# A change to a kernel

A Trainium2 kernel in raw Bass for eight cores. Each change is traced through the code before it is run; then its result is given, and at the end why.

## The inputs

From the reference program:

~~~python
D_MODEL = 1024
BATCH = 8
SEQ = 2048
DEPTH = 4
N_MIXERS = 2
CONV_WIDTH = 3
ML_HEADS = 4
ML_V_DIM = D_MODEL // ML_HEADS
ML_QK_DIM = ML_V_DIM // 2
ML_QK_W = ML_HEADS * ML_QK_DIM
ML_V_W = ML_HEADS * ML_V_DIM
ML_IN_W = 2 * ML_QK_W + 2 * ML_V_W + 2 * ML_HEADS
ML_CHUNK = 64
GATE_SOFTCAP = 15.0
D_FF = ((8 * D_MODEL // 3 + 127) // 128) * 128
EPS = 1e-6
kernel_name = "hybrid_shortconv_mlstm_convffn_adaln"
def setup_inputs(seed: int = 0) -> dict:
    key = jax.random.key(seed)
    ks = jax.random.split(key, 24)
    n_sc = (DEPTH + 1) // 2
    n_ml = DEPTH // 2
    d = D_MODEL
    f32 = jnp.float32
    nrm = lambda k, shape, s: jax.random.normal(k, shape, f32) * s
    return {
        "x": nrm(ks[0], (BATCH, SEQ, d), 1.0),
        "c": nrm(ks[1], (BATCH, d), 1.0),
        "ada_w": nrm(ks[2], (DEPTH, d, 6 * d), 0.2 * d ** -0.5),
        "ada_b": nrm(ks[3], (DEPTH, 6 * d), 0.02),
        "norm_mix_g": 1.0 + nrm(ks[4], (DEPTH, d), 0.05),
        "norm_ffn_g": 1.0 + nrm(ks[5], (DEPTH, d), 0.05),
        "sc_w_in": nrm(ks[6], (n_sc, d, 3 * d), d ** -0.5),
        "sc_conv_w": nrm(ks[7], (n_sc, CONV_WIDTH, d), CONV_WIDTH ** -0.5),
        "sc_w_out": nrm(ks[8], (n_sc, d, d), d ** -0.5),
        "ml_w_in": nrm(ks[9], (n_ml, d, ML_IN_W), d ** -0.5),
        "ml_b_i": nrm(ks[10], (n_ml, ML_HEADS), 0.1),
        "ml_b_f": jnp.linspace(3.0, 6.0, ML_HEADS, dtype=f32)[None, :] + nrm(ks[11], (n_ml, ML_HEADS), 0.1),
        "ml_norm_g": 1.0 + nrm(ks[12], (n_ml, ML_V_W), 0.05),
        "ml_w_out": nrm(ks[13], (n_ml, ML_V_W, d), ML_V_W ** -0.5),
        "ffn_w_up": nrm(ks[14], (DEPTH, d, 2 * D_FF), d ** -0.5),
        "ffn_conv_w": nrm(ks[15], (DEPTH, CONV_WIDTH, 2 * D_FF), CONV_WIDTH ** -0.5),
        "ffn_conv_b": nrm(ks[16], (DEPTH, 2 * D_FF), 0.02),
        "ffn_w_down": nrm(ks[17], (DEPTH, D_FF, d), D_FF ** -0.5),
        "final_norm_g": 1.0 + nrm(ks[18], (d,), 0.05),
    }
~~~

## The kernel

This version passes the check below. Parts that the changes do not touch are left out, as marked.

~~~python
import numpy as np
from contextlib import ExitStack
import concourse.bass as bass
import concourse.mybir as mybir
from concourse.bass_utils import run_bass_kernel_spmd
F32 = mybir.dt.float32
BF16 = mybir.dt.bfloat16
AF = mybir.ActivationFunctionType
ALU = mybir.AluOpType
DT_SIZE = {F32: 4, BF16: 2}
D = 1024
T = 2048
DEPTH = 4
DFF = 2816
NUP = 2 * DFF // 128
NCH = 8
HALF = 1024
TT = 512
NS = 4
EPS = 1e-6
HEADS = 4
DV = 256
DK = 128
VA = DV + 1
KVW = 512 + HEADS * VA
ML_IN = 3080
PL = 320
P_ADAB, P_NMG, P_NFG, P_MIX, P_FCW, P_FCB = 0, 48, 56, 64, 136, 268
P_C = DEPTH * PL
P_FNG = P_C + 8
NP_COLS = P_FNG + 8
def _isap(v):
    return hasattr(v, "tensor") and hasattr(v, "ap")
def _is_dram(ap):
    return "DRAM" in str(ap.space).upper()
def _is_psum(ap):
    return "PSUM" in str(ap.space).upper()
# ... lines 38 to 53 left out
        hi = sum((c - 1) * abs(s) for s, c in free) + 1
# ... lines 55 to 65 left out
class Sched:
    ENGS = ("pe", "dve", "act", "pool", "sp")
    def __init__(self, nc, es):
        self.nc = nc
        self.es = es
        self.semobj = {e: es.enter_context(nc.semaphore("s_" + e)) for e in self.ENGS}
        self.cnt = {e: 0 for e in self.ENGS}
        self.ops = {e: [] for e in self.ENGS}
        self.seen = {e: {} for e in self.ENGS}
        self.mem = {}
        self.dmacnt = {}
        self.nops = 0
    def dma_sem(self, name):
        self.semobj[name] = self.es.enter_context(self.nc.semaphore(name))
        self.dmacnt[name] = 0
        return name
    def _access(self, name, lo, hi, write, tok, deps):
        ivs = self.mem.get(name)
        if ivs is None:
# ... lines 85 to 119 left out
        self.mem[name] = merged
    def op(self, eng, fn, reads=(), writes=(), mark=True, dma=None, extra_deps=()):
        if dma is not None:
            self.dmacnt[dma] += 16
# ... lines 124 to 150 left out
        for k, v in deps.items():
# ... lines 152 to 159 left out
            self.seen[eng][k] = v
            waits.append((k, v))
        self.ops[eng].append((waits, fn, tok if (mark or dma is not None) else None))
        self.nops += 1
        return tok
    def wait_only(self, eng, toks):
        waits = []
        for k, v in toks:
            if self.seen[eng].get(k, 0) < v:
                self.seen[eng][k] = v
                waits.append((k, v))
        self.ops[eng].append((waits, None, None))
    def act(self, out, in_, func, **kw):
        reads = [in_] + [v for k, v in kw.items() if _isap(v) and k != "accum_out"]
        writes = [out] + ([kw["accum_out"]] if "accum_out" in kw else [])
        return self.op("act", lambda e: e.activation(out=out, in_=in_, func=func, **kw), reads, writes)
    def tt(self, out, in0, in1, op):
        return self.op("dve", lambda e: e.tensor_tensor(out=out, in0=in0, in1=in1, op=op), [in0, in1], [out])
    def tt_pool(self, out, in0, in1, op):
        return self.op("pool", lambda e: e.tensor_tensor(out=out, in0=in0, in1=in1, op=op), [in0, in1], [out])
    def copy_pool(self, out, in_):
        return self.op("pool", lambda e: e.tensor_copy(out=out, in_=in_), [in_], [out])
    def stt(self, out, in0, scalar, in1, op0, op1):
        reads = [in0, in1] + ([scalar] if _isap(scalar) else [])
        return self.op("dve", lambda e: e.scalar_tensor_tensor(out=out, in0=in0, scalar=scalar, in1=in1, op0=op0, op1=op1),
                       reads, [out])
    def ts(self, out, in0, s1, s2, op0, op1=None):
        reads = [in0] + [s for s in (s1, s2) if _isap(s)]
        if op1 is None:
            return self.op("dve", lambda e: e.tensor_scalar(out=out, in0=in0, scalar1=s1, scalar2=None, op0=op0), reads, [out])
        return self.op("dve", lambda e: e.tensor_scalar(out=out, in0=in0, scalar1=s1, scalar2=s2, op0=op0, op1=op1), reads, [out])
    def copy(self, out, in_):
        return self.op("dve", lambda e: e.tensor_copy(out=out, in_=in_), [in_], [out])
    def memset(self, ap, val, writes=None):
        return self.op("dve", lambda e: e.memset(ap, val), [], [ap] if writes is None else writes)
    def recip(self, out, in_):
        return self.op("dve", lambda e: e.reciprocal(out=out, in_=in_), [in_], [out])
    def mm(self, out, lhsT, rhs, start, stop, mark):
        return self.op("pe", lambda e: e.matmul(out, lhsT=lhsT, rhs=rhs, start=start, stop=stop),
                       [lhsT, rhs], [out], mark=mark)
    def group(self, out, lhs_list, rhs_list):
        n = len(lhs_list)
        for k in range(n):
            self.mm(out, lhs_list[k], rhs_list[k], k == 0, k == n - 1, k == n - 1)
    def transpose(self, out, in_, ident):
        return self.op("pe", lambda e: e.transpose(out, in_, ident), [in_, ident], [out])
    def dma(self, eng, out, in_, sem, writes=None):
        w = writes if writes is not None else ([] if _is_dram(out) else [out])
        r = [] if _is_dram(in_) else [in_]
        return self.op(eng, lambda e: e.dma_start(out=out, in_=in_), r, w, dma=sem)
# ... lines 210 to 212 left out
        def mk(engname):
            def body(e):
                for waits, fn, tok in me.ops[engname]:
                    for k, v in waits:
                        e.wait_ge(me.semobj[k], v)
                    if fn is None:
                        continue
                    ins = fn(e)
                    if tok is not None:
                        ins.then_inc(me.semobj[tok[0]], 16 if tok[0] in me.dmacnt else 1)
            return body
# ... lines 224 to 230 left out
def build_program(layer_ids, final_norm=True):
    nl = len(layer_ids)
    sc_layers = [l for l in layer_ids if l % 2 == 0]
    ml_layers = [l for l in layer_ids if l % 2 == 1]
    nc = bass.Bass("TRN2", target_bir_lowering=False)
    dr = {}
    dr["xT"] = nc.dram_tensor("xT", [D, T], F32, kind="ExternalInput").ap()
    dr["params"] = nc.dram_tensor("params", [128, NP_COLS], F32, kind="ExternalInput").ap()
    dr["consts"] = nc.dram_tensor("consts", [128, 512], F32, kind="ExternalInput").ap()
    dr["ada_w"] = nc.dram_tensor("ada_w", [nl, D, 6 * D], F32, kind="ExternalInput").ap()
    dr["ffn_w_up"] = nc.dram_tensor("ffn_w_up", [nl, D, 2 * DFF], F32, kind="ExternalInput").ap()
    dr["ffn_w_down"] = nc.dram_tensor("ffn_w_down", [nl, DFF, D], F32, kind="ExternalInput").ap()
    if sc_layers:
        dr["sc_w_in"] = nc.dram_tensor("sc_w_in", [len(sc_layers), D, 3 * D], F32, kind="ExternalInput").ap()
        dr["sc_w_out"] = nc.dram_tensor("sc_w_out", [len(sc_layers), D, D], F32, kind="ExternalInput").ap()
    if ml_layers:
        dr["ml_w_in"] = nc.dram_tensor("ml_w_in", [len(ml_layers), D, ML_IN], F32, kind="ExternalInput").ap()
        dr["ml_w_out"] = nc.dram_tensor("ml_w_out", [len(ml_layers), D, D], F32, kind="ExternalInput").ap()
    yT = nc.dram_tensor("yT", [D, T], F32, kind="ExternalOutput").ap()
    with ExitStack() as es:
        S = Sched(nc, es)
        def sb(name, shape, dt):
            return es.enter_context(nc.sbuf_tensor(name, shape, dt))
        x_sb = sb("x_sb", [128, NCH, T], F32)
        h_sb = sb("h_sb", [128, NCH, HALF], BF16)
        act_sb = sb("act_sb", [128, 22 * HALF], BF16)
        ybuf = sb("ybuf", [128, 8192], BF16)
        tmpU = sb("tmpU", [128, 2 * 4 * 1026], BF16)
        ring = sb("ring", [128, NS, NCH, 512], BF16)
        params = sb("params_sb", [128, NP_COLS], F32)
        consts = sb("consts_sb", [128, 512], F32)
        ident_bf = sb("ident_bf", [128, 128], BF16)
        ones_bf = sb("ones_bf", [128, 128], BF16)
        tri_bf = sb("tri_bf", [128, 128], BF16)
        mods = sb("mods", [128, 2, 48], F32)
        condT = sb("condT", [128, NCH], BF16)
        halo_pr = sb("halo_pr", [128, NCH, 2], BF16)
        halo_u = sb("halo_u", [128, NUP, 2], BF16)
        C32 = sb("C32", [128, HEADS, VA], F32)
        Cbf = sb("Cbf", [128, HEADS, VA], BF16)
        ps = es.enter_context(nc.psum_tensor("ps", [128, 8, 512], F32))
        ident_f = consts[:, 0:128]
        tri_f = consts[:, 128:256]
        posmask_f = consts[:, 256:384]
        ones_f = consts[:, 384:512]
        def view(t, boff, shape, dt):
            n = 1
            for s in shape:
                n *= s
            nb = n * DT_SIZE[dt]
            a = t[:, boff // 2:(boff + nb) // 2]
            if dt != BF16:
                a = a.bitcast(dt)
            if len(shape) == 1:
                return a
            names = " ".join("d%d" % i for i in range(len(shape)))
            kw = {"d%d" % i: shape[i] for i in range(len(shape) - 1)}
            return a.rearrange("p (%s) -> p %s" % (names, names), **kw)
        actv = view(act_sb, 0, [22, HALF], BF16)
        U = [view(tmpU, i * 8208, [4, 1026], BF16) for i in range(2)]
        rs_v = view(tmpU, 0, [2, 512], F32)
        tmpn_v = view(tmpU, 4096, [2, 512], F32)
        accv = view(ybuf, 0, [4, 1024], BF16)
        accg = view(ybuf, 8192, [4, 1024], BF16)
        yb_sc = view(ybuf, 0, [NCH, HALF], BF16)
        yb_ml = view(ybuf, 0, [8, 8, 128], BF16)
        sc_gc = view(act_sb, 0, [4, 1024], BF16)
        sc_pr = view(act_sb, 8192, [4, 1026], BF16)
        sc_cv = view(act_sb, 16400, [4, 1024], BF16)
        kv = view(act_sb, 0, [8, KVW], BF16)
        kvv = kv[:, :, 512:].rearrange("p c (h v) -> p c h v", h=HEADS)
        so_v = view(act_sb, 8 * KVW * 2, [2, 512], BF16)
        o_ = [0]
        def carve(shape, dt):
            n = 1
            for s in shape:
                n *= s
            nb = (n * DT_SIZE[dt] + 3) // 4 * 4
            v = view(tmpU, o_[0], shape, dt)
            o_[0] += nb
            return v
        G1 = carve([64], F32)
        TH = carve([64], F32)
# ... lines 314 to 317 left out
        EX = carve([8, 16], F32)
        AT = carve([2, HEADS, 128], BF16)
        KW = carve([2, HEADS, 128], BF16)
        HH = carve([3, HEADS, DV], BF16)
        DN = carve([8, 4], F32)
        RR = carve([8, 4], F32)
        SSQ = carve([8, 4], F32)
        SQ = carve([8, 4], F32)
        JUNK = carve([HEADS, DV], BF16)
        NUM = view(act_sb, 8 * KVW * 2 + 2048, [8, HEADS, VA], BF16)
        assert o_[0] <= 2 * 8208, o_[0]
        ring_sem = [S.dma_sem("ring%d" % i) for i in range(NS)]
        ld_sem = [S.dma_sem("ld%d" % i) for i in range(NCH)]
        misc_sem = S.dma_sem("ldmisc")
        misc2_sem = S.dma_sem("ldmisc2")
        st_sem = S.dma_sem("st")
        S.dma("sp", params[:, :], dr["params"], misc_sem)
        S.dma("sp", consts[:, :], dr["consts"], misc2_sem)
        xTv = dr["xT"].rearrange("(c p) t -> p c t", p=128)
        for c in range(NCH):
            S.dma("sp", x_sb[:, c, :], xTv[:, c, :], ld_sem[c])
        S.copy(ident_bf[:, :], ident_f)
        S.copy(ones_bf[:, :], ones_f)
        S.copy(tri_bf[:, :], tri_f)
        S.act(condT[:, :], params[:, P_C:P_C + 8], AF.Silu)
        blocks = []
        state = {"issued": 0, "consumed": 0}
        def issue_next():
            i = state["issued"]
            src, kc, ncols = blocks[i]
            s = i % NS
            S.dma("pool", ring[:, s, 0:kc, 0:ncols], src, ring_sem[s], writes=[ring[:, s, :, :]])
            state["issued"] += 1
        def wblock(w_ap, r0, nrows, c0, ncols):
            src = w_ap[r0:r0 + nrows, c0:c0 + ncols].rearrange("(kc p) n -> p kc n", p=128)
            blocks.append((src, nrows // 128, ncols))
            return len(blocks) - 1
        def use_block(bi, hold=0):
            assert bi == state["consumed"], (bi, state["consumed"])
            while state["issued"] < min(len(blocks), bi + NS - hold):
                issue_next()
            state["consumed"] += 1
            return ring[:, bi % NS, :, :]
        def done_block(bi):
            while state["issued"] < min(len(blocks), bi + 1 + NS):
                issue_next()
        bank_rr = [0]
        BANKS = (0, 1, 2, 3, 5, 6, 7)
        def next_bank():
            b = BANKS[bank_rr[0]]
            bank_rr[0] = (bank_rr[0] + 1) % len(BANKS)
            return ps[:, b, :]
        def pcol(col):
            return params[:, col:col + 1]
        def wchunks(slot, m, nk=NCH):
            return [slot[:, k, m * 128:(m + 1) * 128] for k in range(nk)]
        def hcols(sl):
            return [h_sb[:, k, sl] for k in range(NCH)]
        def ada_parts(li):
            l = layer_ids[li]
            slot_l = l % 2
            pb = l * PL
            psa = ps[:, 4, 448:496]
            def reg(j):
                return wblock(dr["ada_w"][li], 0, D, j * 512, 512)
            def consume(j, bi):
                slot = use_block(bi)
                for m in range(4):
                    q = 4 * j + m
                    S.group(psa[:, q:q + 1], wchunks(slot, m), [condT[:, k:k + 1] for k in range(NCH)])
                done_block(bi)
            def finalize():
                md = mods[:, slot_l, :]
                S.tt(md, psa, params[:, pb + P_ADAB:pb + P_ADAB + 48], ALU.add)
                for (o_sc, o_g, pg) in ((8, 16, P_NMG), (32, 40, P_NFG)):
                    a_sc = mods[:, slot_l, o_sc:o_sc + 8]
                    a_g = mods[:, slot_l, o_g:o_g + 8]
                    S.stt(a_sc, a_sc, 1.0, params[:, pb + pg:pb + pg + 8], ALU.add, ALU.mult)
                    S.ts(a_g, a_g, 1.0, None, ALU.add)
            return reg, consume, finalize
        def ada_phase(li):
            reg, consume, finalize = ada_parts(li)
            bis = [reg(j) for j in range(12)]
            def run():
                for j, bi in enumerate(bis):
                    consume(j, bi)
                finalize()
            return run
        def rstd_tile(rsv, tok_cols, sq_dst_fn):
            for c in range(NCH):
                S.act(sq_dst_fn(c), x_sb[:, c, tok_cols], AF.Square)
            pn = next_bank()
            S.group(pn, [ones_bf[:, :]] * NCH, [sq_dst_fn(c) for c in range(NCH)])
            S.act(rsv, pn, AF.Sqrt, scale=1.0 / D, bias=eps_col)
            S.recip(rsv, rsv)
        def norm_steps(hf, gm_ap, sh_ap):
            steps = []
            for t2 in range(2):
                tok = slice(hf * HALF + t2 * TT, hf * HALF + (t2 + 1) * TT)
                hs = slice(t2 * TT, (t2 + 1) * TT)
                rsv = rs_v[:, t2, :]
                def s1(tok=tok, hs=hs):
                    for c in range(NCH):
                        S.act(h_sb[:, c, hs], x_sb[:, c, tok], AF.Square)
                def s2(hs=hs, rsv=rsv):
                    pn = next_bank()
                    S.group(pn, [ones_bf[:, :]] * NCH, [h_sb[:, c, hs] for c in range(NCH)])
                    S.act(rsv, pn, AF.Sqrt, scale=1.0 / D, bias=eps_col)
                    S.recip(rsv, rsv)
                def s3(tok=tok, hs=hs, rsv=rsv):
                    for c in range(NCH):
                        tn = tmpn_v[:, c % 2, :]
                        S.stt(tn, x_sb[:, c, tok], gm_ap[:, c:c + 1], rsv, ALU.mult, ALU.mult)
                        S.act(h_sb[:, c, hs], tn, AF.Identity, bias=sh_ap[:, c:c + 1], scale=1.0)
                steps += [s1, s2, s3]
            return steps
        def norm_phase(hf, gm_ap, sh_ap):
            for st in norm_steps(hf, gm_ap, sh_ap):
                st()
        def xupdate(pb_ap, mc, hf, t2, gate_ap):
            tok = slice(hf * HALF + t2 * TT, hf * HALF + (t2 + 1) * TT)
            xs = x_sb[:, mc, tok]
            S.stt(xs, pb_ap, gate_ap[:, mc:mc + 1], xs, ALU.mult, ALU.add)
        def conv3(dst, src, o, w_cols, bias_col):
            w0, w1, w2 = w_cols
            if bias_col is None:
                S.ts(dst, src[:, o + 2:o + 2 + TT], w2, None, ALU.mult)
            else:
                S.ts(dst, src[:, o + 2:o + 2 + TT], w2, bias_col, ALU.mult, ALU.add)
            S.stt(dst, src[:, o + 1:o + 1 + TT], w1, dst, ALU.mult, ALU.add)
            S.stt(dst, src[:, o:o + TT], w0, dst, ALU.mult, ALU.add)
        def halo_in(dst2, halo_ap, hf):
            if hf == 0:
                S.memset(dst2, 0.0)
            else:
                S.copy(dst2, halo_ap)
        def outproj(wo, hf, md, rhs_fn):
            gate = md[:, 16:24]
            n2 = norm_steps(hf, md[:, 32:40], md[:, 24:32])
            slots = [use_block(bi, hold=i) for i, bi in enumerate(wo)]
            def groups(t2, cg):
                for m in range(4):
                    mc = 4 * cg + m
                    pb_ap = next_bank()
                    S.group(pb_ap, wchunks(slots[cg], m), [rhs_fn(k, t2) for k in range(NCH)])
                    xupdate(pb_ap, mc, hf, t2, gate)
            groups(0, 0)
            groups(0, 1)
            n2[0]()
            groups(1, 0)
            n2[1]()
            groups(1, 1)
            for bi in wo:
                done_block(bi)
            n2[2]()
            n2[3]()
            n2[4]()
            n2[5]()
        def shortconv_phase(li, hf, md):
            l = layer_ids[li]
            j = sc_layers.index(l)
            pb = l * PL
            w_in = dr["sc_w_in"][j]
            seq = []
            for i in range(2):
                seq.append(("gc", i, wblock(w_in, 0, D, D + 512 * i, 512)))
                seq.append(("u", i, wblock(w_in, 0, D, 2 * D + 512 * i, 512)))
                seq.append(("gb", i, wblock(w_in, 0, D, 512 * i, 512)))
            wo = [wblock(dr["sc_w_out"][j], 0, D, 512 * cg, 512) for cg in range(2)]
            def run():
                for kind, i, bi in seq:
                    slot = use_block(bi)
                    for m in range(4):
                        f = 4 * i + m
                        if kind == "u":
                            halo_in(sc_pr[:, m, 0:2], halo_pr[:, f, :], hf)
                        for t2 in range(2):
                            hs = slice(t2 * TT, (t2 + 1) * TT)
                            pb_ap = next_bank()
                            S.group(pb_ap, wchunks(slot, m), hcols(hs))
                            if kind == "gc":
                                S.act(sc_gc[:, m, hs], pb_ap, AF.Copy)
                            elif kind == "u":
                                S.tt(sc_pr[:, m, 2 + t2 * TT:2 + (t2 + 1) * TT], pb_ap, sc_gc[:, m, hs], ALU.mult)
                                wc = [pcol(pb + P_MIX + jj * 8 + f) for jj in range(3)]
                                conv3(sc_cv[:, m, hs], sc_pr[:, m, :], t2 * TT, wc, None)
                                if t2 == 1:
                                    S.copy(halo_pr[:, f, :], sc_pr[:, m, 1024:1026])
                            else:
                                S.tt(yb_sc[:, f, hs], pb_ap, sc_cv[:, m, hs], ALU.mult)
                    done_block(bi)
                outproj(wo, hf, md, lambda k, t2: yb_sc[:, k, t2 * TT:(t2 + 1) * TT])
            return run
        def ffn_phase(li, hf, md, ada_li=None, next_norm=None):
            l = layer_ids[li]
            pb = l * PL
            w_up = dr["ffn_w_up"][li]
            w_dn = dr["ffn_w_down"][li]
            seq = []
            ada = ada_parts(ada_li[0]) if ada_li is not None else None
            for i in range(6):
                ncols = 512 if i < 5 else 256
                aj = ada_li[1] + 2 * i if (ada and i < 3) else None
                seq.append(("v", i, ncols, wblock(w_up, 0, D, DFF + 512 * i, ncols), aj, ada[0](aj) if aj is not None else None))
                aj2 = ada_li[1] + 2 * i + 1 if (ada and i < 3) else None
                seq.append(("g", i, ncols, wblock(w_up, 0, D, 512 * i, ncols), aj2, ada[0](aj2) if aj2 is not None else None))
            dseq = []
            for cg in range(2):
                for kb in range(3):
                    nk = 8 if kb < 2 else 6
                    dseq.append((cg, kb, nk, wblock(w_dn, kb * 1024, nk * 128, cg * 512, 512)))
            def run():
                for si, (kind, i, ncols, bi, aj, abi) in enumerate(seq):
                    slot = use_block(bi)
                    Ub = U[0] if kind == "v" else U[1]
                    for m in range(ncols // 128):
                        jj = 4 * i + m
                        q = jj + (22 if kind == "v" else 0)
                        halo_in(Ub[:, m, 0:2], halo_u[:, q, :], hf)
                        w0, w1, w2 = [pcol(pb + P_FCW + t * NUP + q) for t in range(3)]
                        bc = pcol(pb + P_FCB + q)
                        accs = []
                        for t2 in range(2):
                            hs = slice(t2 * TT, (t2 + 1) * TT)
                            pb_ap = next_bank()
                            S.group(pb_ap, wchunks(slot, m), hcols(hs))
                            S.act(Ub[:, m, 2 + t2 * TT:2 + (t2 + 1) * TT], pb_ap, AF.Copy)
                            acc = (accv if kind == "v" else accg)[:, m, hs]
                            if kind == "v":
                                S.act(acc, pb_ap, AF.Identity, scale=w2, bias=bc)
                            accs.append(acc)
                        if kind == "g":
                            for t2 in range(2):
                                o = t2 * TT
                                S.ts(accs[t2], Ub[:, m, o + 2:o + 2 + TT], w2, bc, ALU.mult, ALU.add)
                        for t2 in range(2):
                            o = t2 * TT
                            S.stt(accs[t2], Ub[:, m, o + 1:o + 1 + TT], w1, accs[t2], ALU.mult, ALU.add)
                        for t2 in range(2):
                            o = t2 * TT
                            S.stt(accs[t2], Ub[:, m, o:o + TT], w0, accs[t2], ALU.mult, ALU.add)
                        S.copy_pool(halo_u[:, q, :], Ub[:, m, 1024:1026])
                        if kind == "g":
                            for t2 in range(2):
                                S.act(accs[t2], accs[t2], AF.Silu)
                            for t2 in range(2):
                                hs = slice(t2 * TT, (t2 + 1) * TT)
                                S.tt_pool(actv[:, jj, hs], accs[t2], accv[:, m, hs], ALU.mult)
                    done_block(bi)
                    if abi is not None:
                        ada[1](aj, abi)
                if ada and ada_li[2]:
                    ada[2]()
                gate = md[:, 40:48]
                side = norm_steps(*next_norm) if next_norm is not None else []
                for di, (cg, kb, nk, bi) in enumerate(dseq):
                    slot = use_block(bi)
                    for m in range(4):
                        mc = 4 * cg + m
                        for t2 in range(2):
                            hs = slice(t2 * TT, (t2 + 1) * TT)
                            pb_ap = next_bank()
                            S.group(pb_ap, wchunks(slot, m, nk), [actv[:, kb * 8 + k, hs] for k in range(nk)])
                            xupdate(pb_ap, mc, hf, t2, gate)
                    done_block(bi)
                    if di < len(side):
                        side[di]()
            return run
        def mlstm_phase(li, hf, md):
            l = layer_ids[li]
            j = ml_layers.index(l)
            pb = l * PL
            w_in = dr["ml_w_in"][j]
            b_g = wblock(w_in, 0, D, 3072, 8)
            b_q = wblock(w_in, 0, D, 0, 512)
            b_k = wblock(w_in, 0, D, 512, 512)
            b_v = [wblock(w_in, 0, D, 1024 + 512 * i, 512) for i in range(2)]
            b_o = [wblock(w_in, 0, D, 2048 + 512 * i, 512) for i in range(2)]
            wo = [wblock(dr["ml_w_out"][j], 0, D, 512 * cg, 512) for cg in range(2)]
            def run():
                if hf == 0:
                    S.memset(C32[:, :, :], 0.0)
                    S.memset(Cbf[:, :, :], 0.0)
                S.memset(kvv[:, :, :, DV:VA], 1.0, writes=[kv[:, :, 512:]])
                slot = use_block(b_g)
                pg = ps[:, 4, 384:448]
                for c8 in range(8):
                    S.group(pg[:, c8 * 8:(c8 + 1) * 8], hcols(slice(c8 * 128, (c8 + 1) * 128)),
                            [slot[:, k, 0:8] for k in range(NCH)])
                done_block(b_g)
                S.tt(G1, pg, params[:, pb + P_MIX + 8:pb + P_MIX + 72], ALU.add)
                S.act(TH, G1, AF.Tanh, scale=1.0 / 15.0)
                th3 = TH.rearrange("p (c g) -> p c g", c=8)
                S.ts(IGt, th3[:, :, 0:4], 15.0, None, ALU.mult)
                S.act(E4, th3[:, :, 4:8], AF.Exp, scale=-15.0)
                S.act(Lp, E4, AF.Ln, bias=one_col, scale=1.0)
                for which, bi in (("q", b_q), ("k", b_k)):
                    slot = use_block(bi)
                    for m in range(HEADS):
                        for t2 in range(2):
                            hs = slice(t2 * TT, (t2 + 1) * TT)
                            pb_ap = next_bank()
                            S.group(pb_ap, wchunks(slot, m), hcols(hs))
                            d_ = yb_ml[:, t2 * 4:(t2 + 1) * 4, (m if which == "q" else 4 + m), :]
                            src = pb_ap.rearrange("p (a b) -> p a b", a=4)
# ... lines 623 to 685 left out
                for c8 in range(8):
                    hb = c8 % 3
                    for h in range(HEADS):
                        S.ts(HH[:, hb, h, :], NUM[:, c8, h, 0:DV], RR[:, c8, h:h + 1], None, ALU.mult)
                    pTb = ps[:, (5, 6, 7)[c8 % 3], :].bitcast(BF16).rearrange("p (h j t) -> p h j t", h=HEADS, j=2)
                    for h in range(HEADS):
                        for jj in range(2):
                            S.transpose(pTb[:, h, jj, :], HH[:, hb, h, jj * 128:(jj + 1) * 128], ident_bf[:, :])
                    on_act = (c8 % 3 == 2)
                    for h in range(HEADS):
                        for jj in range(2):
                            gcol = pcol(pb + P_MIX + 2 * h + jj)
                            if on_act:
                                S.act(yb_ml[:, c8, 2 * h + jj, :], pTb[:, h, jj, :], AF.Copy, scale=gcol)
                            else:
                                S.ts(yb_ml[:, c8, 2 * h + jj, :], pTb[:, h, jj, :], gcol, None, ALU.mult)
                for i, bi in enumerate(b_o):
                    slot = use_block(bi)
                    for m in range(4):
                        f = 4 * i + m
                        for t2 in range(2):
                            hs = slice(t2 * TT, (t2 + 1) * TT)
                            pb_ap = next_bank()
                            S.group(pb_ap, wchunks(slot, m), hcols(hs))
                            so = so_v[:, t2, :]
                            S.act(so, pb_ap, AF.Sigmoid)
                            d_ = yb_ml[:, t2 * 4:(t2 + 1) * 4, f, :]
                            S.tt(d_, d_, so.rearrange("p (a b) -> p a b", a=4), ALU.mult)
                    done_block(bi)
                outproj(wo, hf, md, lambda k, t2: yb_ml[:, t2 * 4:(t2 + 1) * 4, k, :])
            return run
        eps_col = sb("eps_col", [128, 1], F32)
        one_col = sb("one_col", [128, 1], F32)
        S.memset(eps_col[:, :], EPS)
        S.memset(one_col[:, :], 1.0)
        eps_col = eps_col[:, :]
        one_col = one_col[:, :]
        sequence = [ada_phase(0)]
        for li, l in enumerate(layer_ids):
            md = mods[:, l % 2, :]
            for hf in range(2):
                if li == 0 and hf == 0:
                    sequence.append(("norm", hf, md[:, 8:16], md[:, 0:8]))
                if l % 2 == 0:
                    sequence.append(shortconv_phase(li, hf, md))
                else:
                    sequence.append(mlstm_phase(li, hf, md))
                if hf == 0:
                    nn = (1, md[:, 8:16], md[:, 0:8])
                elif li + 1 < nl:
                    md2 = mods[:, layer_ids[li + 1] % 2, :]
                    nn = (0, md2[:, 8:16], md2[:, 0:8])
                else:
                    nn = None
                sequence.append(ffn_phase(li, hf, md, ada_li=((li + 1, 6 * hf, hf == 1) if li + 1 < nl else None), next_norm=nn))
        for item in sequence:
            if isinstance(item, tuple):
                norm_phase(item[1], item[2], item[3])
            else:
                item()
        yTv = yT.rearrange("(c p) t -> p c t", p=128)
        if final_norm:
            fg = params[:, P_FNG:P_FNG + 8]
            for tt in range(4):
                tok = slice(tt * TT, (tt + 1) * TT)
                rsv = rs_v[:, tt % 2, :]
                rstd_tile(rsv, tok, lambda c: h_sb[:, c, 0:TT])
                for c in range(NCH):
                    xs = x_sb[:, c, tok]
                    S.stt(xs, xs, fg[:, c:c + 1], rsv, ALU.mult, ALU.mult)
        tok_last = None
        for c in range(NCH):
            tok_last = S.dma("sp", yTv[:, c, :], x_sb[:, c, :], st_sem)
        S.wait_only("sp", [tok_last])
        S.emit()
        nc._sched_stats = S.stats
    return nc
def _consts():
    c = np.zeros((128, 512), np.float32)
    c[:, 0:128] = np.eye(128, dtype=np.float32)
    j = np.arange(128)[:, None]
    t = np.arange(128)[None, :]
    c[:, 128:256] = (j <= t).astype(np.float32)
    c[:, 256:384] = np.where(j <= t, 0.0, 30000.0)
    c[:, 384:512] = 1.0
    return c
def _chunked(v):
    v = np.asarray(v, np.float32)
    return np.ascontiguousarray(v.reshape(-1, 128).T)
def _params_for_core(b, inp):
    P = np.zeros((128, NP_COLS), np.float32)
    for l in range(DEPTH):
        pb = l * PL
# ... lines 779 to 785 left out
        else:
            P[:, pb + P_MIX:pb + P_MIX + 8] = _chunked(inp["ml_norm_g"][j])
            bif = np.concatenate([np.asarray(inp["ml_b_i"][j], np.float32), np.asarray(inp["ml_b_f"][j], np.float32)])
            P[:, pb + P_MIX + 8:pb + P_MIX + 72] = np.tile(bif, 8)[None, :]
# ... lines 790 to 795 left out
_PROG_CACHE = {}
def _get_prog(layer_ids, final_norm):
    key = (tuple(layer_ids), final_norm)
    if key not in _PROG_CACHE:
        _PROG_CACHE[key] = build_program(list(layer_ids), final_norm)
    return _PROG_CACHE[key]
# ... lines 802 to 826 left out
LAUNCH_GROUPS = [[0, 1, 2, 3]]
def kernel(**inputs):
    inp = {k: np.asarray(v) for k, v in inputs.items()}
    x = inp["x"].astype(np.float32, copy=False)
    consts = _consts()
    params_list = [_params_for_core(b, inp) for b in range(8)]
    xT_list = [np.ascontiguousarray(x[b].T) for b in range(8)]
    for gi, grp in enumerate(LAUNCH_GROUPS):
        xT_list = _launch(grp, gi == len(LAUNCH_GROUPS) - 1, xT_list, inp, params_list, consts)
    out = np.stack([np.ascontiguousarray(xT_list[b].T) for b in range(8)], axis=0)
    return out.astype(np.float32, copy=False)
~~~

## The check

Each version is built for the chip and then run in the instruction-level simulator with its race detector on. The run must end, and the outputs must be finite and agree with the reference within bounds. A version can fail by a data race, a semaphore race, a deadlock, NaN or inf, wrong values, a read of memory that it has not written, or a refusal by the build. The simulator fills memory that was never written with NaN and refuses most reads of bytes that still belong to an earlier tile. The race detector takes semaphore waits and drains, with what follows from them, as order. Queue order serves between TensorE's matmuls and transposes, except in the row-tile case below; on another engine it does not order a compute instruction's write after an earlier compute instruction's read, whatever the distance. It also counts as data races, when nothing orders them, two engines on one PSUM bank and 32-partition quadrant, reads included; two matmuls from different row tiles of one tiling mode into one bank and quadrant; and two Pool instructions in which different Q7 cores both read or both write the same 16 partitions, the cores being counted from each operand's start partition. A wait on an engine's compute instruction covers its earlier compute instructions. Most reads of SBUF or PSUM bytes last written under another tensor's name are refused, padding included.

## Change 1, to the kernel above

~~~diff
--- before.py
+++ after.py
@@ -265,10 +265,12 @@
         mods = sb("mods", [128, 2, 48], F32)
         condT = sb("condT", [128, NCH], BF16)
         halo_pr = sb("halo_pr", [128, NCH, 2], BF16)
-        halo_u = sb("halo_u", [128, NUP, 2], BF16)
+        halo_u = sb("halo_u", [128, 2, NUP], F32)
+        corr_u = sb("corr_u", [128, NUP, 2], F32)
         C32 = sb("C32", [128, HEADS, VA], F32)
         Cbf = sb("Cbf", [128, HEADS, VA], BF16)
         ps = es.enter_context(nc.psum_tensor("ps", [128, 8, 512], F32))
+        psf = ps[:, :, :].rearrange("p b n -> p (b n)")
         ident_f = consts[:, 0:128]
         tri_f = consts[:, 128:256]
         posmask_f = consts[:, 256:384]
@@ -287,7 +289,6 @@
             kw = {"d%d" % i: shape[i] for i in range(len(shape) - 1)}
             return a.rearrange("p (%s) -> p %s" % (names, names), **kw)
         actv = view(act_sb, 0, [22, HALF], BF16)
-        U = [view(tmpU, i * 8208, [4, 1026], BF16) for i in range(2)]
         rs_v = view(tmpU, 0, [2, 512], F32)
         tmpn_v = view(tmpU, 4096, [2, 512], F32)
         accv = view(ybuf, 0, [4, 1024], BF16)
@@ -327,15 +328,17 @@
         NUM = view(act_sb, 8 * KVW * 2 + 2048, [8, HEADS, VA], BF16)
         assert o_[0] <= 2 * 8208, o_[0]
         ring_sem = [S.dma_sem("ring%d" % i) for i in range(NS)]
-        ld_sem = [S.dma_sem("ld%d" % i) for i in range(NCH)]
+        ld_sem = [S.dma_sem("ld%d" % i) for i in range(2 * NCH)]
         misc_sem = S.dma_sem("ldmisc")
         misc2_sem = S.dma_sem("ldmisc2")
         st_sem = S.dma_sem("st")
         S.dma("sp", params[:, :], dr["params"], misc_sem)
         S.dma("sp", consts[:, :], dr["consts"], misc2_sem)
         xTv = dr["xT"].rearrange("(c p) t -> p c t", p=128)
-        for c in range(NCH):
-            S.dma("sp", x_sb[:, c, :], xTv[:, c, :], ld_sem[c])
+        for hf in range(2):
+            for c in range(NCH):
+                hs = slice(hf * HALF, (hf + 1) * HALF)
+                S.dma("sp", x_sb[:, c, hs], xTv[:, c, hs], ld_sem[2 * c + hf])
         S.copy(ident_bf[:, :], ident_f)
         S.copy(ones_bf[:, :], ones_f)
         S.copy(tri_bf[:, :], tri_f)
@@ -363,6 +366,12 @@
                 issue_next()
         bank_rr = [0]
         BANKS = (0, 1, 2, 3, 5, 6, 7)
+        PAIRS = (0, 2, 6)
+        pair_rr = [0]
+        def next_pair():
+            b = PAIRS[pair_rr[0]]
+            pair_rr[0] = (pair_rr[0] + 1) % len(PAIRS)
+            return b
         def next_bank():
             b = BANKS[bank_rr[0]]
             bank_rr[0] = (bank_rr[0] + 1) % len(BANKS)
@@ -386,22 +395,24 @@
                     q = 4 * j + m
                     S.group(psa[:, q:q + 1], wchunks(slot, m), [condT[:, k:k + 1] for k in range(NCH)])
                 done_block(bi)
-            def finalize():
-                md = mods[:, slot_l, :]
-                S.tt(md, psa, params[:, pb + P_ADAB:pb + P_ADAB + 48], ALU.add)
+            def finalize(lo, hi):
+                md = mods[:, slot_l, lo:hi]
+                S.tt(md, psa[:, lo:hi], params[:, pb + P_ADAB + lo:pb + P_ADAB + hi], ALU.add)
                 for (o_sc, o_g, pg) in ((8, 16, P_NMG), (32, 40, P_NFG)):
                     a_sc = mods[:, slot_l, o_sc:o_sc + 8]
                     a_g = mods[:, slot_l, o_g:o_g + 8]
-                    S.stt(a_sc, a_sc, 1.0, params[:, pb + pg:pb + pg + 8], ALU.add, ALU.mult)
-                    S.ts(a_g, a_g, 1.0, None, ALU.add)
+                    if lo <= o_sc < hi:
+                        S.stt(a_sc, a_sc, 1.0, params[:, pb + pg:pb + pg + 8], ALU.add, ALU.mult)
+                    if lo <= o_g < hi:
+                        S.ts(a_g, a_g, 1.0, None, ALU.add)
             return reg, consume, finalize
-        def ada_phase(li):
-            reg, consume, finalize = ada_parts(li)
-            bis = [reg(j) for j in range(12)]
+        ada0 = ada_parts(0)
+        def ada_head():
+            bis = [ada0[0](j) for j in range(4)]
             def run():
                 for j, bi in enumerate(bis):
-                    consume(j, bi)
-                finalize()
+                    ada0[1](j, bi)
+                ada0[2](0, 16)
             return run
         def rstd_tile(rsv, tok_cols, sq_dst_fn):
             for c in range(NCH):
@@ -479,13 +490,15 @@
             pb = l * PL
             w_in = dr["sc_w_in"][j]
             seq = []
+            first = li == 0 and hf == 0
             for i in range(2):
-                seq.append(("gc", i, wblock(w_in, 0, D, D + 512 * i, 512)))
-                seq.append(("u", i, wblock(w_in, 0, D, 2 * D + 512 * i, 512)))
-                seq.append(("gb", i, wblock(w_in, 0, D, 512 * i, 512)))
+                for n, (kind, c0) in enumerate((("gc", D), ("u", 2 * D), ("gb", 0))):
+                    bi = wblock(w_in, 0, D, c0 + 512 * i, 512)
+                    aj = 4 + 3 * i + n if first else None
+                    seq.append((kind, i, bi, aj, ada0[0](aj) if first else None))
             wo = [wblock(dr["sc_w_out"][j], 0, D, 512 * cg, 512) for cg in range(2)]
             def run():
-                for kind, i, bi in seq:
+                for kind, i, bi, aj, abi in seq:
                     slot = use_block(bi)
                     for m in range(4):
                         f = 4 * i + m
@@ -506,6 +519,10 @@
                             else:
                                 S.tt(yb_sc[:, f, hs], pb_ap, sc_cv[:, m, hs], ALU.mult)
                     done_block(bi)
+                    if abi is not None:
+                        ada0[1](aj, abi)
+                if first:
+                    ada0[2](16, 40)
                 outproj(wo, hf, md, lambda k, t2: yb_sc[:, k, t2 * TT:(t2 + 1) * TT])
             return run
         def ffn_phase(li, hf, md, ada_li=None, next_norm=None):
@@ -513,64 +530,84 @@
             pb = l * PL
             w_up = dr["ffn_w_up"][li]
             w_dn = dr["ffn_w_down"][li]
+            todo = []
+            if li == 0 and hf == 0:
+                todo += [(ada0, 10), (ada0, 11)]
+            if ada_li is not None:
+                ada = ada_parts(ada_li[0])
+                todo += [(ada, ada_li[1] + n) for n in range(6)]
+            every = 2 if len(todo) > 6 else 3
             seq = []
-            ada = ada_parts(ada_li[0]) if ada_li is not None else None
+            nblk = [0]
+            def with_ada(entry):
+                nblk[0] += 1
+                extra = None
+                if nblk[0] % every == 0 and todo:
+                    a, aj = todo.pop(0)
+                    extra = (a, aj, a[0](aj))
+                seq.append((entry, extra))
             for i in range(6):
                 ncols = 512 if i < 5 else 256
-                aj = ada_li[1] + 2 * i if (ada and i < 3) else None
-                seq.append(("v", i, ncols, wblock(w_up, 0, D, DFF + 512 * i, ncols), aj, ada[0](aj) if aj is not None else None))
-                aj2 = ada_li[1] + 2 * i + 1 if (ada and i < 3) else None
-                seq.append(("g", i, ncols, wblock(w_up, 0, D, 512 * i, ncols), aj2, ada[0](aj2) if aj2 is not None else None))
-            dseq = []
+                with_ada(("v", i, ncols, wblock(w_up, 0, D, DFF + 512 * i, ncols)))
+                with_ada(("g", i, ncols, wblock(w_up, 0, D, 512 * i, ncols)))
+            nup = len(seq)
             for cg in range(2):
                 for kb in range(3):
                     nk = 8 if kb < 2 else 6
-                    dseq.append((cg, kb, nk, wblock(w_dn, kb * 1024, nk * 128, cg * 512, 512)))
+                    with_ada((cg, kb, nk, wblock(w_dn, kb * 1024, nk * 128, cg * 512, 512)))
+            assert not todo
+            def ada_step(extra):
+                if extra is None:
+                    return
+                a, aj, abi = extra
+                a[1](aj, abi)
+                if a is ada0:
+                    if aj == 11:
+                        a[2](40, 48)
+                elif aj == 11:
+                    a[2](0, 48)
             def run():
-                for si, (kind, i, ncols, bi, aj, abi) in enumerate(seq):
+                wcol = [params[:, pb + P_FCW + t * NUP:pb + P_FCW + (t + 1) * NUP] for t in range(3)]
+                if hf == 1:
+                    S.tt(corr_u[:, :, 0], halo_u[:, 0, :], wcol[0], ALU.mult)
+                    S.tt(corr_u[:, :, 1], halo_u[:, 1, :], wcol[1], ALU.mult)
+                    S.tt(corr_u[:, :, 0], corr_u[:, :, 0], corr_u[:, :, 1], ALU.add)
+                    S.tt(corr_u[:, :, 1], halo_u[:, 1, :], wcol[0], ALU.mult)
+                pend = []
+                def flush():
+                    while pend:
+                        acc, av, jj = pend.pop(0)
+                        S.act(acc, acc, AF.Silu)
+                        S.tt_pool(actv[:, jj, :], acc, av, ALU.mult)
+                for (kind, i, ncols, bi), extra in seq[:nup]:
                     slot = use_block(bi)
-                    Ub = U[0] if kind == "v" else U[1]
                     for m in range(ncols // 128):
                         jj = 4 * i + m
                         q = jj + (22 if kind == "v" else 0)
-                        halo_in(Ub[:, m, 0:2], halo_u[:, q, :], hf)
                         w0, w1, w2 = [pcol(pb + P_FCW + t * NUP + q) for t in range(3)]
                         bc = pcol(pb + P_FCB + q)
-                        accs = []
+                        pr = next_pair()
                         for t2 in range(2):
                             hs = slice(t2 * TT, (t2 + 1) * TT)
-                            pb_ap = next_bank()
-                            S.group(pb_ap, wchunks(slot, m), hcols(hs))
-                            S.act(Ub[:, m, 2 + t2 * TT:2 + (t2 + 1) * TT], pb_ap, AF.Copy)
-                            acc = (accv if kind == "v" else accg)[:, m, hs]
-                            if kind == "v":
-                                S.act(acc, pb_ap, AF.Identity, scale=w2, bias=bc)
-                            accs.append(acc)
+                            S.group(ps[:, pr + t2, :], wchunks(slot, m), hcols(hs))
+                        acc = (accv if kind == "v" else accg)[:, m, :]
+                        o = pr * 512
+                        S.act(acc, psf[:, o:o + 1024], AF.Identity, scale=w2, bias=bc)
+                        if hf == 0:
+                            S.act(halo_u[:, :, q], psf[:, o + 1022:o + 1024], AF.Copy)
+                        flush()
+                        S.stt(acc[:, 1:1024], psf[:, o:o + 1023], w1, acc[:, 1:1024], ALU.mult, ALU.add)
+                        S.stt(acc[:, 2:1024], psf[:, o:o + 1022], w0, acc[:, 2:1024], ALU.mult, ALU.add)
+                        if hf == 1:
+                            S.tt(acc[:, 0:2], acc[:, 0:2], corr_u[:, q, :], ALU.add)
                         if kind == "g":
-                            for t2 in range(2):
-                                o = t2 * TT
-                                S.ts(accs[t2], Ub[:, m, o + 2:o + 2 + TT], w2, bc, ALU.mult, ALU.add)
-                        for t2 in range(2):
-                            o = t2 * TT
-                            S.stt(accs[t2], Ub[:, m, o + 1:o + 1 + TT], w1, accs[t2], ALU.mult, ALU.add)
-                        for t2 in range(2):
-                            o = t2 * TT
-                            S.stt(accs[t2], Ub[:, m, o:o + TT], w0, accs[t2], ALU.mult, ALU.add)
-                        S.copy_pool(halo_u[:, q, :], Ub[:, m, 1024:1026])
-                        if kind == "g":
-                            for t2 in range(2):
-                                S.act(accs[t2], accs[t2], AF.Silu)
-                            for t2 in range(2):
-                                hs = slice(t2 * TT, (t2 + 1) * TT)
-                                S.tt_pool(actv[:, jj, hs], accs[t2], accv[:, m, hs], ALU.mult)
+                            pend.append((acc, accv[:, m, :], jj))
                     done_block(bi)
-                    if abi is not None:
-                        ada[1](aj, abi)
-                if ada and ada_li[2]:
-                    ada[2]()
+                    ada_step(extra)
+                flush()
                 gate = md[:, 40:48]
                 side = norm_steps(*next_norm) if next_norm is not None else []
-                for di, (cg, kb, nk, bi) in enumerate(dseq):
+                for di, ((cg, kb, nk, bi), extra) in enumerate(seq[nup:]):
                     slot = use_block(bi)
                     for m in range(4):
                         mc = 4 * cg + m
@@ -582,6 +619,7 @@
                     done_block(bi)
                     if di < len(side):
                         side[di]()
+                    ada_step(extra)
             return run
         def mlstm_phase(li, hf, md):
             l = layer_ids[li]
@@ -720,7 +758,7 @@
         S.memset(one_col[:, :], 1.0)
         eps_col = eps_col[:, :]
         one_col = one_col[:, :]
-        sequence = [ada_phase(0)]
+        sequence = [ada_head()]
         for li, l in enumerate(layer_ids):
             md = mods[:, l % 2, :]
             for hf in range(2):
@@ -737,7 +775,7 @@
                     nn = (0, md2[:, 8:16], md2[:, 0:8])
                 else:
                     nn = None
-                sequence.append(ffn_phase(li, hf, md, ada_li=((li + 1, 6 * hf, hf == 1) if li + 1 < nl else None), next_norm=nn))
+                sequence.append(ffn_phase(li, hf, md, ada_li=((li + 1, 6 * hf) if li + 1 < nl else None), next_norm=nn))
         for item in sequence:
             if isinstance(item, tuple):
                 norm_phase(item[1], item[2], item[3])
~~~

### Trace

**Step 1. The hunks, in order.**
- `halo_u` becomes `[128, 2, NUP]` F32. `corr_u` `[128, NUP, 2]` F32 is new. `psf` is a flat view of `ps`.
- The `U` views on tmpU are removed.
- `ld_sem` grows to 16, and x is loaded by halves.
- `PAIRS = (0, 2, 6)` and `next_pair` give bank pairs 0-1, 2-3 and 6-7.
- `finalize(lo, hi)` is partial and acts on columns of `psa` (bank 4, 448:496) and `mods`.
- `ada_head` consumes blocks 0 to 3. The first short-conv takes 4 to 9, and its ffn takes 10 and 11.
- In the ffn, ada blocks are spread by `every` over up and down blocks, a conv reads PSUM directly, and `corr_u` supplies the halo for hf 1.
- The ffn down loop calls `ada_step(extra)` after `side[di]()`.
- The call site passes `(li + 1, 6 * hf)`.

**Step 2. Space.** `halo_u` goes from 176 to 352 bytes per partition, and `corr_u` adds 352. Growth is 528 bytes, and the growth is small.

**Step 3. Loads.** Semaphore index `2 * c + hf` runs from 0 to 15, one DMA each. Each half of `x_sb[:, c, :]` is written once under the same name. No semaphore is shared between flights, so the Trainium skill's DMA page warning about two DMAs on one semaphore does not apply.

**Step 4. Ada for layer 0.** `ada_head` registers four blocks, giving q 0 to 15, then `finalize(0, 16)`. It writes mods 0:16 and scales 8:16, because 0 <= 8 < 16; o_g = 16 is excluded. The norm reads 8:16 and 0:8, both written.

Short-conv trips: (i=0, n=0) aj 4, (0,2) aj 6, (1,2) aj 9. Columns 16 to 39 are filled, and `finalize(16, 40)` covers gate 16:24 and shift and scale 24:40. It adds 1 to o_g 16 and scales o_sc 32. `outproj` reads 16:40 afterwards. Registration order matches use order: each ada block is registered right after its main block and consumed after it, while `wo` follows both.

Does DVE's bank 4 read in `finalize(0, 16)` meet the PE write of consume 4? The norm's `S.stt` follows it on DVE, the ACT Identity waits for that, and the gc matmuls wait for `h_sb`. The chain orders them.

**Step 5. Ada schedule, li 0 hf 0.** todo is ada0 10 and 11, then six of layer 1: eight entries, so `every = 2`. Eighteen blocks give slots 2, 4, ..., 18; the eight land on 2 to 16, so `assert not todo` holds. Block 4 carries aj 11 and runs `finalize(40, 48)`. The first read of `md[:, 40:48]` is in the down loop, after it.

Does the next bank 4 write, layer 1 aj 0 at block 6, race that read? Blocks 5 and 6 contain eight pair uses, and with three pairs the fourth waits for DVE reads queued after the finalize. It closes there.

**Step 6. Ada schedule, li 0 hf 1.** todo is layer 1, aj 6 to 11: six entries, so `every = 3`. Slots are 3, 6, 9, 12, 15, 18, carrying aj 6, 7, 8, 9, 10, 11. The up phase has 12 blocks, so `nup = 12`; the down blocks are 13 to 18, di 0 to 5. Thus aj 10 comes at di 2 and aj 11 at di 5. The only finalize for layer 1 is `elif aj == 11: a[2](0, 48)`, at di 5.

Who reads layer 1's `mods` before that? At the call site, hf 1 with li + 1 < nl gives `nn = (0, md2[:, 8:16], md2[:, 0:8])`, md2 being `mods[:, 1, :]`. `norm_steps` returns s1, s2, s3 for t2 0, then the same for t2 1. In the loop, `side[di]()` precedes `ada_step(extra)`:
- di 0: s1. di 1: s2.
- di 2: s3, whose `S.stt(tn, x_sb[...], gm_ap[:, c:c + 1], rsv, ...)` reads `mods[:, 1, 8:16]`, and whose ACT reads `mods[:, 1, 0:8]` as bias.
- di 5: the second s3, still before the finalize of that trip.

Has anything written `mods[:, 1, :]` earlier? Layer 0 uses slot `l % 2 = 0`, with finalizes on slot 0 only. There is no memset of `mods`. The old code ran `ada[2]()` before the down loop; that call is gone. So side[2] reads bytes never written, on every schedule: the dependency tracker cannot add an ordering to a write that is emitted later. The value is the NaN fill, which goes through `tn` into `h_sb` and on into layer 1.

There is a second defect in the same place. At di 2, x is updated only for cg 0 (mc 0 to 3), whereas side[0] squares all eight chunks. Is that new? The old loop had six down blocks, and cg 1 is di 3 to 5; the old side steps ran at the same di. For hf 1 the next norm is for half 0, whose x is not changed by half 1's down loop; for hf 0 it is half 1. So that is sound, and the suspicion falls.

**Step 7. The conv arithmetic.** Identity gives w2*u + b over 1024 columns. The first stt adds w1*u[t-1] for t >= 1, the second w0*u[t-2] for t >= 2. For hf 1, `corr_u` col 0 is h0*w0 + h1*w1 and col 1 is h1*w0, with h0, h1 = columns 1022 and 1023. That matches the three-tap conv. The in-place bf16 update has equal in and out positions. Each stt has one PSUM tensor input, as the PSUM page demands; a read over two adjacent banks stays in one partition.

**Step 8. Two engines on one bank.** For hf 0, ACT's `S.act(halo_u[:, :, q], psf[:, o + 1022:o + 1024], AF.Copy)` reads bank pr+1. DVE's stt waits for Identity through `acc`, but no SBUF operand ties it to the halo copy. The Trainium skill's PSUM page counts ACT and DVE reads of one bank and quadrant as a collision. Whether the scheduler orders two reads in PSUM lies in left-out parts of `op` and `_access` (`_is_psum` is defined for something), so this stays possible, not certain.

**Step 9. Remaining places.** `flush` defers Silu and the Pool product by one m; v's `accv` for the next block is written only after tracked readers. `flush()` runs before the down loop reads `actv`. Removing `U` leaves tmpU to the norm and mlstm views. `next_bank` and `next_pair` share banks through the same `ps` tracking.

**Step 10. Weighing.** The bank sharing of step 8 rests on unseen lines. The read of `mods[:, 1, :]` in step 6 is certain on every schedule: three down blocks before its only finalize, in bytes nothing has written. The forecast is a failure there, as a read of never-written memory, which would show as NaN.

Verdict before the run: it reads memory that it has not written, or goes out of bounds (chance of passing: 3 in 100).

### Result

The version read memory that it had not written, or went out of bounds.

~~~text
RuntimeError: Attempt to read data for sbuf tensor mods (id: 17) accessed memory that's uninitialized
~~~

## Trying a fix

Step 6 found this: the message's uninitialized `mods` is the layer 1 slot read by side[2] at di 2, before `a[2](0, 48)` at di 5. A repair must finish aj 11 before the down loop; `every = 2` for all todo lists does so at every layer change, needing no partial finalize.

~~~diff
--- before.py
+++ after.py
@@ -537,5 +537,5 @@
                 ada = ada_parts(ada_li[0])
                 todo += [(ada, ada_li[1] + n) for n in range(6)]
-            every = 2 if len(todo) > 6 else 3
+            every = 2
             seq = []
             nblk = [0]
~~~

With six entries the ada blocks land on slots 2 to 12, all in the up phase, so aj 11 and `a[2](0, 48)` precede the down loop and every side step. Eight entries still end at slot 16, so the assert holds. Registration and use orders stay equal, and no space is added. The remaining risk is step 8's shared PSUM bank, which rests on left-out lines; it weighs less than the closed fault. Chance of passing: 88 in 100.

The patched version passed the check.

The run confirms that the read of unwritten `mods` is gone and that no other fault shows; the patched version was not run on a chip. The patch cures it, but gives up ada blocks between down blocks in six-entry lists.

"A repair must finish aj 11 before the down loop" is too strong: `side[2]` needs only columns 0:16, filled by `aj` 0 to 3, so an earlier partial finalize would also serve.

## Why change 1 failed

The rule is that a version can fail by a read of memory that it has not written, as the check states, and the simulator refused this one. Before the change, `ada[2]()` ran before the down loop and so before every side step.

A chip would use leftover SBUF bytes, so layer 1 would be wrong. By the same code, the norms before the mixer for half 0 of layers 2 and 3 would read the modulation left in their slot two layers earlier (not run).

The trace in hindsight. The forecast was right, and step 6 decided it.

Step 6 says "There is a second defect in the same place"; there is none, as that step itself ends by finding.

Step 6 says "The value is the NaN fill, which goes through `tn` into `h_sb` and on into layer 1", and step 10 says "which would show as NaN"; the simulator refused the read as "uninitialized" instead, so no NaN went on.

These numbers recount correctly: 528 bytes of growth, slots 2 to 16 and 3 to 18, `aj` 10 at `di` 2.

Step 8 rested on the left-out parts of `op` and `_access`. The patched version keeps the two reads it names and passed, so the detector's objection did not arise there; the chip is not settled by that. Step 9's tracked readers rest on the same unseen code.

To carry over. When a change spreads work that used to finish before a loop across that loop, list each reader of its result inside the loop, and compare the trip that reads with the trip that writes, by number, and where both fall in one trip, their order within it.
